# A change to a kernel

A Trainium2 kernel in raw Bass. Each change is traced through the code before it is run; then its result is given, and at the end why.

## The inputs

From the reference program:

~~~python
D_MODEL = 1024
BATCH = 1
SEQ = 256
DEPTH = 2
GRID_W = 64
CTX_LEN = 256
D_FF = ((8 * D_MODEL // 3 + 255) // 256) * 256
HALF_STEP = 0.5
N_MOD = 9
RMS_EPS = 1e-6
NEG_INF = -1e30
CONV_CH = D_MODEL // 4
CONV_K = 3
POOL_CH = D_MODEL // 4
POOL_WINDOWS = (2, 4, 8, 16)
POOL_GROUP = POOL_CH // 4
NA_HEAD_DIM = 64
NA_CH = D_MODEL // 2
NA_HEADS = NA_CH // NA_HEAD_DIM
NA_KH_MAX = 8
NA_KW = 16
NA_QC = 16
NA_KB = NA_QC + NA_KW - 1
D_MIX = CONV_CH + POOL_CH + NA_CH
OFF_B = CONV_CH
OFF_C = 2 * CONV_CH
OFF_P = 3 * CONV_CH
OFF_Q = 3 * CONV_CH + POOL_CH
OFF_K = OFF_Q + NA_CH
OFF_V = OFF_K + NA_CH
D_IN = OFF_V + NA_CH
HEAD_DIM = 64
SWA_Q_HEADS = 8
SWA_KV_HEADS = 2
SWA_WINDOW = 128
SB_HEADS = 8
SB_Q_BLOCK = 128
MOBA_HEADS = 8
MOBA_BLOCK = 256
MOBA_TOPK = 3
MOBA_Q_CHUNK = 16
BRANCH_WIDTH = 512
N_BRANCHES = 3
D_FF_2 = 2816
CONV_WIDTH = 3
ROPE_THETA = 10000.0
D_IN_2 = sum(IN_SIZES)
_drawn_inputs = setup_inputs
def setup_inputs(seed=0):
    out = dict(first_inputs(seed))
    for name, value in second_inputs(seed + 1).items():
        if name != "x":
            out[name + "_2"] = value
    return out
def setup_inputs(seed=0):
    import zlib
    import numpy as np
    out = dict(_drawn_inputs(seed))
    spreads = {}
    factors = {'b_mod': 2.696,
     'norm_g': 3.592,
     'rpb': 8.0,
     'norm_mix_2': 3.762,
     'sinks_2': 7.261,
     'norm_ffn_2': 2.798,
     'conv_b_2': 5.707,
     'norm_final_2': 2.822}
    for name, (base, spread) in spreads.items():
        noise = np.random.default_rng([zlib.crc32(name.encode()), seed]).standard_normal(out[name].shape)
        drawn = base * np.exp(spread * noise) if base else spread * noise
        out[name] = __import__('jax').numpy.asarray(drawn.astype(out[name].dtype))
    for name, factor in factors.items():
        out[name] = (out[name] * factor).astype(out[name].dtype)
    return out
~~~

## The kernel

This version passes the check below. Parts that the changes do not touch are left out, as marked.

~~~python
import concourse.bass as bass
from concourse import mybir
from contextlib import ExitStack
import numpy as np
F32 = mybir.dt.float32
F32R = mybir.dt.float32r
ALU = mybir.AluOpType
ACT = mybir.ActivationFunctionType
AX = mybir.AxisListType
P = 128
D = 1024
KD = D // P
S = 256
DEPTH = 2
DFF = 2816
FT = DFF // P
THIRDS = (8, 8, 6)
EPS = 1e-6
# ... lines 19 to 22 left out
N_QKV = 30
N_GATE = 24
SWA_TILES = 6
Y_HI = (0, 1, 16, 17, 8, 9, 10, 11)
Y_LO = (2, 3, 18, 19, 12, 13, 14, 15)
Y_ORDER = (4, 5, 6, 0, 1, 2, 3, 7)
Y_JOINT = 3
JOINT = 3
SLOTS = 4
# ... lines 32 to 65 left out
        lo, hi = np.clip(t - w // 2, 0, S), np.clip(t + w - w // 2, 0, S)
# ... lines 67 to 77 left out
        self.kind, self.n, self.k, self.width, self.source, self.start = kind, n, k, width, source, start
        self.more = more
        self.quads = more.get("quads", False)
        self.stride = 4
def build_program(nc, x, c, ctx, c_ctx, w_mod, b_mod, norm_g, ffn_w_in, ffn_w_out, w_in, conv_w, pool_w,
                  pool_scale, rpb, w_out, final_g, norm_mix_2, w_in_2, b_gate_2, sinks_2, w_branch_2,
                  w_out_2, norm_ffn_2, w_up_2, conv_w_2, conv_b_2, w_down_2, norm_final_2, consts, out):
    K = 1024
    base = 17 * K
    region = {}
# ... lines 88 to 90 left out
        region[name] = at
        at += size
    top = [at]
    def fixed(name, shape, dt, offset):
        return nc.alloc_sbuf_tensor_at(name, shape, dt, offset=offset)
    def small(name, shape, dt=F32):
        t = fixed(name, shape, dt, top[0])
        top[0] += (int(np.prod(shape[1:])) * 4 + 31) // 32 * 32
        return t
    X = fixed("X", [P, KD, 512], F32, region["x"])
    H_hi = fixed("H_hi", [P, KD, 512], F32R, region["h"])
# ... lines 102 to 104 left out
    U = fixed("U", [P, N_IN, 512], F32, region["g"])
    U_r = fixed("U_r", [P, N_IN, 512], F32R, region["g"])
    T1 = fixed("T1", [P, KD, 512], F32, region["g"])
# ... lines 108 to 116 left out
    quad_first = [fixed("quad_first0", [P, KD, QUAD], F32, region["h"]), fixed("quad_first1", [P, KD, QUAD], F32, region["h"] + 16 * K),
                  fixed("quad_first2", [P, KD, QUAD], F32, region["g"] + 24 * K)]
    X2 = fixed("X2", [P, KD, S], F32, region["x"] + 24 * K)
    gates = fixed("gates", [P, N_GATE, S], F32, region["x"])
    H2_hi = fixed("H2_hi", [P, KD, S], F32R, region["x"] + 32 * K)
# ... lines 122 to 128 stand in the diff
    O_lo = fixed("O_lo", [P, 12, S], F32R, region["mod"] + 12 * K)
    tokens_out = fixed("tokens_out", [P, 2, D], F32, region["g"] + 16 * K)
    raw = fixed("raw", [P, SLOTS, 1024], F32, region["raw"])
    w_hi = fixed("w_hi", [P, SLOTS, 1024], F32R, region["hi"])
# ... lines 133 to 138 left out
    sq = fixed("sq", [P, 2, 512], F32, region["scr"] + 8 * K)
# ... lines 140 to 142 left out
    sb_e = [fixed(f"sb_e{j}", [P, 2, 384], F32, region["scr"] + 12 * K if j == 3 else region["g"] + (30 + 3 * j) * K)
            for j in range(4)]
    k_swap = fixed("k_swap", [P, S], F32, region["bias"] + 8 * K)
    rope_t = fixed("rope_t", [P, 2, S], F32, region["bias"] + 9 * K)
# ... lines 147 to 152 stand in the diff
    neg_max = small("neg_max", [P, 16])
    row_sum = small("row_sum", [P, 16])
    row_inv = small("row_inv", [P, 16])
    sink = small("sink", [P, DEPTH * 8])
# ... lines 157 to 176 left out
    n_row_tiles = (n_rows + P - 1) // P
# ... lines 178 to 190 left out
    def vec(name, index, n=1):
        i = vec_at[name] + index
        return vecs[:, bass.ds(i, n)] if not isinstance(i, int) else vecs[:, i:i + n]
# ... lines 194 to 197 left out
    psum = nc.alloc_psum_tensor("psum", [P, 8, 512], F32)
    bank = [psum[:, b, :] for b in range(8)]
    STAT = bank[4]
# ... lines 201 to 203 left out
    def sem(name):
        return nc.alloc_semaphore(name)
# ... lines 206 to 215 left out
    acc_done = sem("acc_done")
    acc_free = sem("acc_free")
# ... lines 218 to 223 left out
    mod_ready = sem("mod_ready")
# ... lines 225 to 231 left out
    sq_done = sem("sq_done")
    sq_added = sem("sq_added")
    stat_done = sem("stat_done")
    rms_done = sem("rms_done")
# ... lines 236 to 241 stand in the diff
    h_lo_done = sem("h_lo_done")
    memset_done = sem("memset_done")
    init_t = sem("init_t")
    init_copy = sem("init_copy")
# ... lines 246 to 282 left out
    final_mul = sem("final_mul")
# ... lines 284 to 286 left out
    plan = []
# ... lines 288 to 290 left out
    splits = [0]
    GLU_TILES = 2 * DEPTH * FT
    def gemm(kind, n, k, width, source, **more):
        ph = Phase(kind, n, k, width, source, units[0], **more)
        ph.g0 = hidden[0]
        ph.gm0 = hidden[0] - GLU_TILES
        ph.h0 = splits[0] - KD
        if kind == "branch":
            ph.merge0 = 8 * ph.more["layer"]
            ph.h0 = splits[0]
            splits[0] += KD
        if kind in ("glu", "conv_glu"):
            hidden[0] += n // 2
        if ph.quads:
# ... lines 305 to 319 stand in the diff
            plan.append(("mod_read", (0, "scale")))
        plan.append(("norm", nm))
        n_norm[0] += 1
# ... lines 323 to 340 left out
    def ffn(width, w1, w2, seg, stats, conv_layer=None, quads_at=(), then_read={}):
# ... lines 342 to 349 left out
    for layer in range(DEPTH):
# ... lines 351 to 369 left out
        width = S if last else 512
# ... lines 371 to 376 left out
        plan.append(("attend", attend))
        attend["after"] = gemm("residual", KD, KD, width, plain_source(w_out[layer]), seg=layer * 3 + 1, stats=True,
                               moving="y", norm_next=n_norm[0], attend=attend)
        norm("mod", width=width, seg=layer * 3 + 2)
# ... lines 381 to 389 stand in the diff
        plan.append(("attend", dict(block=2, layer=layer, streams=1, fill=fill)))
        br = w_branch_2[layer]
# ... lines 392 to 394 left out
        gemm("residual", KD, KD, S, plain_source(w_out_2[layer]), seg=None, stats=True, moving="merged",
             norm_next=n_norm[0])
        norm("plain", gain=("norm_ffn", layer * KD))
        ffn(S, w_up_2[layer], w_down_2[layer], None, True, conv_layer=layer)
# ... lines 399 to 416 left out
        return dict(n=n, what=what, pair=pair, qt=qt, layer=layer, c0=4 * (n % 4), masked=counts["masked"],
                    swa=counts["swa"], inv=counts["inv"], first=False)
# ... lines 419 to 430 left out
        two, layer = at_["streams"] == 2, at_["layer"]
# ... lines 432 to 470 left out
        layer = at_["layer"]
# ... lines 472 to 505 left out
    for kind, ph in plan:
# ... lines 507 to 517 left out
        for what, arg in ph["items"]:
# ... lines 519 to 557 left out
    for kind, ph in plan:
# ... lines 559 to 579 left out
        ph = at_["fill"]
# ... lines 581 to 585 left out
        what, hp = j["what"], j["pair"]
# ... lines 587 to 592 left out
    def quad_weights(q0, i, half):
        if isinstance(i, int):
            layer, col = (q0 + i) // LAYER_QUADS, (q0 + i) % LAYER_QUADS * QUAD
        else:
# ... lines 597 to 602 stand in the diff
            return None
        if m == "g":
            return g_lo_done, ph.more["hidden_end"] - ph.k + k + 1
        return h_lo_done, ph.h0 + k + 1
# ... lines 607 to 619 left out
    def moving_of(ph):
        m = ph.more.get("moving", "h")
        if ph.kind in ("glu",) or (m == "h" and ph.more.get("dst") == "U"):
            return H_hi, H_lo
        if m == "g":
            return (G_hi, G_lo) if ph.more["seg"] is not None else (G2_hi, G2_lo)
        return H2_hi, H2_lo
# ... lines 627 to 655 left out
        for kind, ph in plan:
# ... lines 657 to 682 left out
    def _(act):
        def split_ahead(ph, u, i):
            t = ph.start + u + AHEAD + ph.stride * i
            slot = (ph.start + u + AHEAD) % SLOTS
            if isinstance(t, int) and t >= total:
                return
            act.wait_ge(raw_in[slot], 16 * ((ph.start + u + AHEAD) // SLOTS + 1) + 16 // SLOTS * ph.stride * i)
            at_least(act, acc_done, t - 3)
            act.activation(w_hi[:, slot, :], raw[:, slot, :], ACT.Copy).then_inc(hi_done, 1)
        act.wait_ge(init_copy, 1)
        act.wait_ge(memset_done, 3)
        for s, name in enumerate(("c", "c_ctx")):
# ... lines 695 to 700 stand in the diff
        def act_quads():
# ... lines 702 to 726 stand in the diff
                    b = (ph.start + v) % 4
                    if k == "glu":
                        step_end = ph.start + ph.stride * (i + 1)
                        if v < 2:
                            act.wait_ge(acc_done, t + 1)
                            at_least(act, acc_free, step_end - ph.stride - 2 + 2 * v)
                            act.activation(sil[:, v, 0:width], bank[b][:, 0:width], ACT.Silu).then_inc(silu_done, 1)
                        else:
                            act.wait_ge(acc_free, step_end + 2 * (v - 3))
                            act.activation(G_hi[:, 2 * i + v - 2, 0:width], g32[:, v - 2, 0:width],
                                           ACT.Copy).then_inc(g_hi_done, 1)
                    elif k == "conv_glu":
                        layer, third = ph.more["layer"], ph.more["third"]
                        if u < 2 and not first:
                            hidden_hi(ph, i - 1, u)
                        f = (0 if u < 2 else FT) + third * 8 + 2 * i + u % 2
                        g = ph.g0 + 2 * i + u % 2
                        if u == 1:
# ... lines 745 to 751 stand in the diff
                        else:
                            at_least(act, g_lo_done, g - 1)
                            dst = g32
                        act.activation(dst[:, u % 2, 0:S], bank[b][:, 0:S], ACT.Identity,
                                       scale=vec("conv_w_2", (layer * 3 + 2) * 2 * FT + f),
                                       bias=vec("conv_b_2", layer * 2 * FT + f)).then_inc(conv0_done, 1)
                    elif k == "branch" and i == 2:
                        for e in range(2):
                            f = 2 * u + e
                            act.wait_ge(merge_step, ph.merge0 + 4 + u + 1)
                            ins = act.activation(H2_hi[:, f, :], merged[:, f, :], ACT.Copy)
                        ins.then_inc(h_hi_done, 2)
            n4, left = phase_steps(ph)
# ... lines 765 to 776 left out
        def hidden_hi(ph, i, e):
            act.wait_ge(g_mul_done, ph.gm0 + 2 * i + e + 1)
            act.activation(G2_hi[:, 2 * i + e, :], g32[:, e, 0:S], ACT.Copy).then_inc(g_hi_done, 1)
        def silu_conv(ph, i, e):
            act.wait_ge(acc_free, ph.start + 4 * i + e + 1)
# ... lines 782 to 791 stand in the diff
                seg = nm["seg"]
                for k in range(KD):
                    act.wait_ge(n_mul, nm["a0"] + k + 1)
                    for s in range(width // S):
# ... lines 796 to 810 stand in the diff
            for j in range(2):
                act.activation(U[:, 4 + j, 0:w], U[:, j, 0:w], ACT.Copy,
                               scale=vec("conv_w", (layer * 3 + 1) * 2 + j)).then_inc(mix_act, 1)
        def act_pooled(mx):
            layer = mx["layer"]
            for s in range(mx["streams"]):
                act.wait_ge(mix_pe, mx["pe0"] + 2 * s + 2)
                for j in range(2):
                    act.activation(U[:, 6 + j, s * S:s * S + S], bank[4 + s][:, j * S:j * S + S], ACT.Copy,
                                   scale=vec("pool_scale", layer * 2 + j)).then_inc(mix_act, 1)
        def act_unit(at_, q, part, parts):
# ... lines 822 to 824 left out
            if part == parts - 1:
                f = ph.more["tiles"][q]
                width = ph.more["widths"][q]
                src = bank[q % 2][:, 0:width]
# ... lines 829 to 833 left out
                else:
                    act.activation(gates[:, f - N_QKV, :], src, ACT.Identity,
                                   bias=vec("b_gate", at_["layer"] * N_GATE + f - N_QKV)).then_inc(acc_free, 1)
# ... lines 837 to 901 left out
        for kind, ph in plan:
# ... lines 903 to 915 left out
    def _(dve):
        def split_ahead(ph, u, i):
            t = ph.start + u + AHEAD + ph.stride * i
            slot = (ph.start + u + AHEAD) % SLOTS
            if isinstance(t, int) and t >= total:
                return
            dve.wait_ge(hi_done, t + 1)
            dve.tensor_tensor(w_lo[:, slot, :], raw[:, slot, :], w_hi[:, slot, :].bitcast(F32),
                              ALU.subtract).then_inc(lo_done, 1)
        def dve_vectors(tile):
            dve.wait_ge(init_t, tile + 1)
            used = min(P, n_rows - tile * P)
            dve.tensor_copy(vecs[:, tile * P:tile * P + used], bank[4 + tile % 2][:, 0:used]).then_inc(init_copy, 1)
        def dve_tokens():
            for tile in range(1, n_row_tiles):
                dve_vectors(tile)
            for f in range(KD):
# ... lines 933 to 938 stand in the diff
            dve.tensor_copy(mod_rows[:, :], bank[5][:, :]).then_inc(quad_rows, 1)
        def quad_sums(q):
            flat = modv[:, :, :, :, :].rearrange("p g a k s -> p (g a k s)")
            dst = flat[:, bass.ds(8 * q, 8)].rearrange("p (u s) -> p u s", s=2)
            src = bank[7][:, :].rearrange("p (u j r) -> p u r j", j=4, r=32)[:, :, 0:2, :]
            dve.wait_ge(quad_turned, q + 1)
            dve.tensor_reduce(dst, src, AX.X, ALU.add).then_inc(quad_summed, 1)
# ... lines 946 to 955 left out
        def dve_mod(seg, part):
            layer, i = seg // 3, seg % 3
            a0, a1 = (0, 2) if part == "scale" else (2, 3)
            n = (a1 - a0) * KD
            dst = modv[:, seg, a0:a1, :, :].rearrange("p a k s -> p (a k) s")
            dve.wait_ge(quad_summed, 6 * seg + 2 * a1)
            for s in range(2):
                ins = dve.tensor_tensor(dst[:, :, s], dst[:, :, s], vec("b_mod", layer * 72 + i * 24 + a0 * KD, n), ALU.add)
# ... lines 964 to 967 left out
            if part == "scale":
                for s in range(2):
                    ins = dve.scalar_tensor_tensor(modv[:, seg, 1, :, s], modv[:, seg, 1, :, s], 1.0,
                                                   vec("norm_g", layer * 24 + i * 8, KD), ALU.add, ALU.mult)
# ... lines 972 to 987 stand in the diff
                        if v >= 2:
                            g = ph.g0 + 2 * i + v - 2
                            dve.wait_ge(acc_done, t + 1)
                            dve.wait_ge(silu_done, g + 1)
                            at_least(dve, g_lo_done, g - 1)
                            dve.tensor_tensor(g32[:, v - 2, 0:width], bank[b][:, 0:width], sil[:, v - 2, 0:width],
                                              ALU.mult).then_inc(acc_free, 2)
                    elif k == "conv_glu":
                        layer, third = ph.more["layer"], ph.more["third"]
# ... lines 997 to 1002 stand in the diff
                                                 ALU.mult, ALU.add).then_inc(conv1_done, 1)
                        dve.wait_ge(conv1_done, m + 1)
                        dve.scalar_tensor_tensor(dst[:, 2:S], bank[b][:, 0:S - 2],
                                                 vec("conv_w_2", layer * 3 * 2 * FT + f), dst[:, 2:S],
                                                 ALU.mult, ALU.add).then_inc(acc_free, 1)
                        if u >= 2:
                            dve.wait_ge(acc_free, t + 1)
# ... lines 1010 to 1012 left out
                    elif k == "residual":
                        f = 4 * i + u
                        dve.wait_ge(acc_done, t + 1)
                        if ph.more["seg"] is None:
                            dve.tensor_tensor(X2[:, f, :], bank[b][:, 0:S], X2[:, f, :], ALU.add).then_inc(acc_free, 1)
                        else:
                            for s in range(width // S):
                                cols = slice(s * S, s * S + S)
                                ins = dve.scalar_tensor_tensor(X[:, f, cols], bank[b][:, cols],
# ... lines 1022 to 1032 stand in the diff
                    elif k == "branch":
                        g = gates[:, 8 * i + 2 * u:8 * i + 2 * u + 2, :].rearrange("p f t -> p (f t)")
                        m = merged[:, 2 * u:2 * u + 2, :].rearrange("p f t -> p (f t)")
                        tmp = sil[:, u % 2, :]
                        dve.wait_ge(gate_done, 3 * ph.more["layer"] + i + 1)
                        dve.wait_ge(acc_done, t + 1)
                        if i == 0:
                            dve.tensor_tensor(m, bank[b][:, :], g, ALU.mult).then_inc(acc_free, 1)
                        else:
                            dve.tensor_tensor(tmp, bank[b][:, :], g, ALU.mult).then_inc(acc_free, 1)
                            dve.wait_ge(acc_free, t + 1)
                            dve.tensor_tensor(m, m, tmp, ALU.add).then_inc(merge_step, 1)
# ... lines 1045 to 1049 left out
            n4, left = phase_steps(ph)
            if k == "branch":
                for i in range(n4):
                    step(i, i == 0, i == n4 - 1)
            else:
# ... lines 1055 to 1089 stand in the diff
            dve.wait_ge(acc_free, mx["unit_of"][5])
            dve.tensor_tensor(U[:, 0:2, 0:w], U[:, 4:6, 0:w], U[:, 0:2, 0:w], ALU.mult).then_inc(mix_dve, 1)
            for j in range(2):
# ... lines 1093 to 1095 left out
                dve.scalar_tensor_tensor(y[:, :, 1:S], z[:, :, 0:S - 1], vec("conv_w", layer * 6 + j), y[:, :, 1:S],
                                         ALU.mult, ALU.add).then_inc(mix_dve, 1)
                dve.wait_ge(mix_dve, d0 + 2 * j + 2)
                dve.scalar_tensor_tensor(y[:, :, 0:S - 1], z[:, :, 1:S], vec("conv_w", layer * 6 + 4 + j), y[:, :, 0:S - 1],
                                         ALU.mult, ALU.add).then_inc(mix_dve, 1)
# ... lines 1101 to 1110 left out
        def dve_pooled(mx):
            w = mx["streams"] * S
            dve.wait_ge(mix_act, mx["act0"] + 2 + 2 * mx["streams"])
            src = U[:, 6:8, 0:w]
# ... lines 1115 to 1263 left out
                    dve_conv_out(at_["mixed"])
                elif what == "pooled":
                    dve_pooled(at_["mixed"])
# ... lines 1267 to 1278 stand in the diff
                dve_norm(ph)
            elif kind == "attend":
                dve_attend(ph)
        for q in range(4):
            dve.wait_ge(final_t, q + 1)
            tb, fh = q // 2, q % 2
            dve.tensor_copy(tokens_out[:, tb, fh * 512:fh * 512 + 512], bank[q][:, :]).then_inc(final_copy, 1)
    @blk.gpsimd
# ... lines 1287 to 1292 stand in the diff
        def pool_w_load(layer):
            for g in range(4):
                lo = HD * (g % 2)
                pool.dma_start(pool_bd[lo:lo + HD, g // 2, lo:lo + HD], pool_w[layer, g]).then_inc(s_small, 16)
        def bias_load(layer):
            for b in range(2):
                for h in range(8):
                    src = bass.AP(tensor=rpb.tensor, offset=rpb[layer, h].offset + (5 - b) * 31 - 48,
                                  ap=[[1, 64], [31, 6], [1, 64]])
                    pool.dma_start(bias_t[64 * b:64 * b + 64, h, :, :], src).then_inc(s_bias, 16)
# ... lines 1303 to 1305 left out
        def square_sum(r, width):
            at_least(pool, stat_done, r)
            for k in range(1, KD - 1):
                pool.wait_ge(sq_done, KD * r + k + 1)
                if k > 1:
                    pool.wait_ge(sq_added, (KD - 2) * r + k - 1)
                pool.tensor_tensor(sq_sum[:, 0:width], sq[:, 0, 0:width] if k == 1 else sq_sum[:, 0:width],
                                   sq[:, k % 2, 0:width], ALU.add).then_inc(sq_added, 1)
        def pool_gemm(ph):
            k, width = ph.kind, ph.width
            if k in ("glu", "conv_glu"):
                hi, lo = (G_hi, G_lo) if k == "glu" else (G2_hi, G2_lo)
                def step(i, first, last):
                    for e in range(2):
                        g = ph.g0 + 2 * i + e
                        pool.wait_ge(g_hi_done, g + 1)
                        pool.tensor_tensor(lo[:, 2 * i + e, 0:width], g32[:, e, 0:width],
# ... lines 1323 to 1329 stand in the diff
                        f = 2 * u + e
                        pool.wait_ge(h_hi_done, ph.h0 + 2 * u + 2)
                        pool.tensor_tensor(H2_lo[:, f, :], merged[:, f, :], H2_hi[:, f, :].bitcast(F32),
                                           ALU.subtract).then_inc(h_lo_done, 1)
        def pool_mixers(mx):
            streams = mx["streams"]
            n = [mx["pool0"]]
            def step(ins):
                ins.then_inc(mix_pool, 1)
                n[0] += 1
                pool.wait_ge(mix_pool, n[0])
            pool.wait_ge(acc_free, mx["unit_of"][7])
            pool.wait_ge(s_tables, 16)
            for s in range(streams):
# ... lines 1344 to 1348 left out
                src, dst = pool_a, pool_b
                for g, (left, right, lo_, hi_) in enumerate(((1, 0, 1, 280), (1, 1, 2, 279), (2, 2, 4, 277), (4, 4, 8, 272))):
# ... lines 1351 to 1355 left out
                    src, dst = dst, src
                step(pool.tensor_tensor(pool_c[:, s, :, :], pool_c[:, s, :, :], U[:, 6:8, a:a + S], ALU.subtract))
                assert n[0] == mx["q_pool"][s]
        def pool_rope(r):
            w, t0 = len(r["tiles"]), r["tiles"][0]
            cos = table("cos").unsqueeze(1).to_broadcast([P, w, S])
            pool.wait_ge(rope_pe, r["r"] + 1)
# ... lines 1363 to 1376 stand in the diff
            elif kind == "gemm" and ph.kind != "fill":
                pool_gemm(ph)
            elif kind == "norm":
# ... lines 1380 to 1394 left out
    def _(pe):
# ... lines 1396 to 1443 left out
        def y_product(ph, o, slot, k, start, stop):
            wh, wl = (w[:, slot, k * P:k * P + P] for w in (w_hi, w_lo))
            xh, xl = U_r[:, Y_HI[k], 0:ph.width], U_r[:, Y_LO[k], 0:ph.width]
            pe.matmul(o[:, 0:ph.width], wh, xh, start=start, stop=False)
# ... lines 1448 to 1462 stand in the diff
                    v = u
                    b_w = b
# ... lines 1465 to 1468 left out
                    joint = first and ph.kind != "branch" and moving_wait(ph, 0) and m in ("h", "g", "merged")
                    if joint and u == 0:
                        pe.wait_ge(lo_done, t + JOINT)
                        if m == "g":
                            pe.wait_ge(acc_free, ph.start - (2 if ph.more["seg"] is not None else 1))
# ... lines 1474 to 1476 left out
                                    [(v, k) for k in range(kk - 2, kk) for v in range(JOINT)]
                        else:
# ... lines 1479 to 1485 stand in the diff
                            pe.matmul(o, wh, xh[:, k, 0:width], start=k == 0, stop=False)
                            pe.matmul(o, wl, xh[:, k, 0:width], start=False, stop=False)
                            ins = pe.matmul(o, wh, xl[:, k, 0:width], start=False, stop=k == kk - 1)
                            if k == kk - 1:
                                ins.then_inc(acc_done, 1)
# ... lines 1491 to 1501 left out
                    if ph.kind == "branch":
                        for half in range(2):
                            for k in range(kk):
# ... lines 1505 to 1509 left out
                                ins = pe.matmul(o, wh, xl[:, 4 * i + k, :], start=False, stop=k == kk - 1)
                    elif m == "y":
                        for k in range(kk):
# ... lines 1513 to 1519 stand in the diff
                            pe.matmul(o, wh, xh[:, k, 0:width], start=k == 0, stop=False)
                            pe.matmul(o, wl, xh[:, k, 0:width], start=False, stop=False)
                            ins = pe.matmul(o, wh, xl[:, k, 0:width], start=False, stop=k == kk - 1)
                    ins.then_inc(acc_done, 1)
            n4, left = phase_steps(ph)
# ... lines 1525 to 1537 stand in the diff
            for tb in range(width // P):
                pe.matmul(STAT[:, tb:tb + 1], sq_sum[:, tb * P:tb * P + P], ones[:, 0:1], start=tb == 0, stop=False)
            pe.wait_ge(sq_done, KD * (r + 1))
            for tb in range(width // P):
# ... lines 1542 to 1551 stand in the diff
                for q in range(4):
                    tb, fh = q // 2, q % 2
                    pe.wait_ge(final_mul, KD + KD)
# ... lines 1555 to 1566 left out
        def pe_mix_step(at_, k):
# ... lines 1568 to 1574 left out
            first, last = k == Y_ORDER[0], k == Y_ORDER[-1]
# ... lines 1576 to 1757 left out
        for kind, ph in plan:
# ... lines 1759 to 1789 left out
~~~

## The check

Each version is built for the chip and then run in the instruction-level simulator with its race detector on. The run must end, and the outputs must be finite and agree with the reference within bounds. A version can fail by a data race, a semaphore race, a deadlock, NaN or inf, wrong values, a read of memory that it has not written, or a refusal by the build. The simulator fills memory that was never written with NaN and refuses most reads of bytes that still belong to an earlier tile.

## Change 1, to the kernel above

~~~diff
--- before.py
+++ after.py
@@ -122,7 +122,10 @@
     H2_lo = fixed("H2_lo", [P, KD, S], F32R, region["x"] + 40 * K)
     U2 = fixed("U2", [P, N_QKV, S], F32, region["g"])
     merged = fixed("merged", [P, KD, S], F32, region["g"] + 30 * K)
-    T2 = fixed("T2", [P, KD, S], F32, region["g"])
+    T2 = fixed("T2", [P, KD, S], F32, region["g"] + 30 * K)
+    XG_hi = fixed("XG_hi", [P, KD, S], F32R, region["mod"])
+    XG_lo = fixed("XG_lo", [P, KD, S], F32R, region["mod"] + 8 * K)
+    spread_copy = fixed("spread_copy", [P, S], F32, region["bias"] + 10 * K)
     G2_hi = fixed("G2_hi", [P, 8, S], F32R, region["g"])
     G2_lo = fixed("G2_lo", [P, 8, S], F32R, region["g"] + 8 * K)
     O_hi = fixed("O_hi", [P, 12, S], F32R, region["mod"])
@@ -147,6 +150,8 @@
     const = small("const", [P, CONSTS.shape[1]])
     ones = small("ones", [P, P])
     eps = small("eps", [P, 1])
+    eps2 = small("eps2", [P, 1])
+    gain2 = small("gain2", [P, KD])
     rstd_tok = small("rstd_tok", [P, 4])
     warm = small("warm", [P, 5 + 8 * DEPTH])
     modv = small("modv", [P, 6, 3, KD, 2])
@@ -236,6 +241,12 @@
     rstd_done = sem("rstd_done")
     diag_done = sem("diag_done")
     rstd_spread = sem("rstd_spread")
+    xg_hi = sem("xg_hi")
+    xg_lo = sem("xg_lo")
+    gain_done = sem("gain_done")
+    stat_mixed = sem("stat_mixed")
+    rs_done = sem("rs_done")
+    rs_copied = sem("rs_copied")
     n_mul = sem("n_mul")
     n_aff = sem("n_aff")
     h_hi_done = sem("h_hi_done")
@@ -305,15 +316,28 @@
             ph.quad0 = quads[0]
             quads[0] += n // 4
         units[0] += n
+        if plan and plan[-1][0] == "norm" and plan[-1][1]["kind"] in ("plain", "double"):
+            ph.more["raw_first"] = nm = plan[-1][1]
+            nm["next"] = ph
         plan.append(("gemm", ph))
         return ph
     n_norm = [0]
     affines = [0]
+    shifts = [0]
+    raws = [0]
+    rs_count = [0]
     def norm(kind, **more):
-        nm = dict(kind=kind, r=n_norm[0], h0=splits[0], a0=affines[0], **more)
-        if kind in ("mod", "plain"):
+        nm = dict(kind=kind, r=n_norm[0], h0=splits[0], a0=affines[0], f0=shifts[0], x0=raws[0], rs0=rs_count[0], **more)
+        if kind != "final":
             splits[0] += KD
             affines[0] += KD
+            if kind == "mod":
+                shifts[0] += KD
+            else:
+                raws[0] += KD
+                rs_count[0] += 4 * (more["gain"][0] == "norm_ffn")
+                before = [ph for what, ph in plan if what == "gemm"][-1]
+                before.more["raw_split"] = nm
         plan.append(("norm_stats", nm))
         if more.get("ahead"):
             plan.append(("quads", None))
@@ -381,9 +405,8 @@
         ffn(width, ffn_w_in[layer, 1], ffn_w_out[layer, 1], layer * 3 + 2, True,
             quads_at=() if last else (("glu", 0), ("glu", 1), ("glu", 2)),
             then_read={} if last else {0: ((2, "gate"),), 2: ((3, "scale"), (3, "gate"))})
-    norm("renorm", gain=("final_g", 0))
     for layer in range(DEPTH):
-        norm("plain", gain=("norm_mix", layer * KD))
+        norm("double" if layer == 0 else "plain", gain=("norm_mix", layer * KD))
         gemm("store", SWA_TILES, KD, S, plain_source(w_in_2[layer]), moving="h", dst="U2", f0=0)
         fill = gemm("fill", N_QKV - SWA_TILES + N_GATE, KD, S, plain_source(w_in_2[layer], SWA_TILES * P), moving="h", dst="U2",
                     tiles=tuple(range(SWA_TILES, N_QKV + N_GATE)), widths=(S,) * (N_QKV - SWA_TILES + N_GATE), layer=layer)
@@ -597,6 +620,14 @@
             layer = (q0 + 1) // LAYER_QUADS
             col = (q0 - layer * LAYER_QUADS) * QUAD + i * QUAD
         return kpc(w_mod[layer])[:, 4 * half:4 * half + 4, bass.ds(col, QUAD)]
+    def gain_of(nm, k):
+        if nm["kind"] == "double":
+            return gain2[:, k:k + 1]
+        return vec(nm["gain"][0], nm["gain"][1] + k)
+    def spread_of(nm):
+        return STAT[:, S:2 * S] if nm["kind"] == "double" else STAT[:, 0:S]
+    def stat_width(nm):
+        return 512 if nm["kind"] == "double" else nm.get("width", S)
     def moving_wait(ph, k):
         m = ph.more.get("moving", "h")
         if ph.kind == "branch" or m == "y":
@@ -695,6 +726,7 @@
             ins = act.activation(c_pad[:, :, s], vec(name, 0, KD), ACT.Silu)
         ins.then_inc(c_ready, 1)
         def act_tokens():
+            act.activation(warm[:, 0:1], eps[:, 0:1], ACT.Sqrt)
             for f in range(KD):
                 act.wait_ge(init_copy, f + n_row_tiles + 1)
                 square(0, f, X[:, f, :])
@@ -702,25 +734,37 @@
             for t in range(AHEAD):
                 act.wait_ge(raw_in[t], 16)
                 act.activation(w_hi[:, t, :], raw[:, t, :], ACT.Copy).then_inc(hi_done, 1)
-        def square(r, k, src):
+        def square(r, k, src, gain=None):
             if isinstance(k, int):
                 at_least(act, sq_added, (KD - 2) * r + (k - 2 if k > 2 else k // 2))
                 if k == 1:
                     at_least(act, stat_done, r)
             else:
                 act.wait_ge(sq_added, k + (KD - 2) * r - 2)
-            act.activation(sq[:, k % 2, 0:src.shape[-1]], src, ACT.Square).then_inc(sq_done, 1)
+            ins = act.activation(sq[:, k % 2, 0:src.shape[-1]], src, ACT.Square)
+            if gain is not None:
+                ins = act.activation(sq[:, k % 2, S:2 * S], src, ACT.Square, scale=gain)
+            ins.then_inc(sq_done, 1)
         def act_gemm(ph):
             k = ph.kind
             squares = k == "residual" and ph.more["stats"]
             def square_after(f):
                 act.wait_ge(acc_free, ph.start + f + 1)
-                square(ph.more["norm_next"], f, X[:, f, 0:ph.width] if ph.more["seg"] is not None else X2[:, f, :])
+                src = X[:, f, 0:ph.width] if ph.more["seg"] is not None else X2[:, f, :]
+                nm = ph.more.get("raw_split")
+                square(ph.more["norm_next"], f, src, vec("final_g", f) if nm and nm["kind"] == "double" else None)
+                if nm:
+                    if nm["kind"] == "double":
+                        act.wait_ge(gain_done, 1)
+                    act.activation(XG_hi[:, f, :], src, ACT.Copy, scale=gain_of(nm, f)).then_inc(xg_hi, 1)
             width = ph.width
+            if squares:
+                act.activation(warm[:, ph.more["norm_next"]:ph.more["norm_next"] + 1], eps[:, 0:1], ACT.Sqrt)
             def step(i, first, last, n_units=ph.stride):
                 for u in range(n_units):
                     t = ph.start + u + ph.stride * i
-                    split_ahead(ph, u, i)
+                    if not (first and u == 0 and "raw_first" in ph.more):
+                        split_ahead(ph, u, i)
                     if squares and not (first and u == 0):
                         square_after(4 * i + u - 1)
                     v = u
@@ -745,7 +789,10 @@
                             silu_conv(ph, i, 0)
                         if u == 2:
                             silu_conv(ph, i, 1)
-                        act.wait_ge(acc_done, t + 1)
+                        if first and "raw_first" in ph.more:
+                            act.wait_ge(rs_done, ph.more["raw_first"]["rs0"] + u + 1)
+                        else:
+                            act.wait_ge(acc_done, t + 1)
                         if u < 2:
                             at_least(act, g_mul_done, g - GLU_TILES - 1)
                             dst = sil
@@ -782,10 +829,15 @@
             act.activation(sil[:, e, 0:S], sil[:, e, 0:S], ACT.Silu).then_inc(silu_done, 1)
         def act_norm_stats(nm):
             r, width = nm["r"], nm.get("width", S)
-            act.activation(warm[:, r:r + 1], eps[:, 0:1], ACT.Sqrt)
+            if "next" in nm:
+                split_ahead(nm["next"], 0, 0)
             act.wait_ge(stat_done, r + 1)
-            act.activation(rstd_tok[:, 0:width // P], STAT[:, 0:width // P], ACT.Sqrt, scale=1.0 / D, bias=eps[:, 0:1]) \
-               .then_inc(rms_done, 1)
+            if nm["kind"] == "double":
+                act.wait_ge(stat_mixed, 1)
+            ins = act.activation(rstd_tok[:, 0:width // P], STAT[:, 0:width // P], ACT.Sqrt, scale=1.0 / D, bias=eps[:, 0:1])
+            if nm["kind"] == "double":
+                ins = act.activation(rstd_tok[:, 2:4], rstd_tok[:, 2:4], ACT.Sqrt, scale=1.0 / D, bias=eps2[:, 0:1])
+            ins.then_inc(rms_done, 1)
         def act_norm(nm):
             r, width = nm["r"], nm.get("width", S)
             if nm["kind"] == "mod":
@@ -796,15 +848,10 @@
                         ins = act.activation(T1[:, k, s * S:s * S + S], T1[:, k, s * S:s * S + S], ACT.Identity,
                                              scale=modv[:, seg, 1, k, s:s + 1], bias=modv[:, seg, 0, k, s:s + 1])
                     ins.then_inc(n_aff, 1)
-            elif nm["kind"] == "plain":
-                name, at0 = nm["gain"]
+            elif nm["kind"] in ("plain", "double"):
                 for k in range(KD):
                     act.wait_ge(n_mul, nm["a0"] + k + 1)
-                    act.activation(T2[:, k, :], T2[:, k, :], ACT.Copy, scale=vec(name, at0 + k)).then_inc(n_aff, 1)
-            elif nm["kind"] == "renorm":
-                for k in range(KD):
-                    act.wait_ge(final_mul, k + 1)
-                    square(r + 1, k, X2[:, k, :])
+                    act.activation(H2_hi[:, k, :], T2[:, k, :], ACT.Copy).then_inc(h_hi_done, 1)
         def act_conv(mx):
             layer, w = mx["layer"], mx["streams"] * S
             act.wait_ge(mix_dve, mx["dve0"] + 1)
@@ -933,6 +980,9 @@
                 dve.wait_ge(init_t, n_row_tiles + f + 1)
                 dve.tensor_copy(X[:, f, :], bank[f % 4][:, :]).then_inc(init_copy, 1)
         dve_vectors(0)
+        def dve_gains():
+            dve.wait_ge(init_copy, n_row_tiles)
+            dve.tensor_tensor(gain2[:, :], vec("final_g", 0, KD), vec("norm_mix", 0, KD), ALU.mult).then_inc(gain_done, 1)
         def quad_to_rows(q):
             dve.wait_ge(quad_pe, 2 * q + 2)
             at_least(dve, quad_turned, q)
@@ -972,16 +1022,41 @@
             elif i != 1:
                 ins = dve.tensor_scalar(modv[:, seg, 2, :, :], modv[:, seg, 2, :, :], 0.5, None, ALU.mult)
             ins.then_inc(mod_ready, 1)
+        def m_of(ph):
+            return ph.more.get("moving", "h")
+        def spread_raw(ph, u):
+            nm = ph.more["raw_first"]
+            o = bank[(ph.start + u) % 4][:, 0:S]
+            dve.wait_ge(acc_done, ph.start + u + 1)
+            dve.tensor_tensor(o, o, spread_copy[:, :], ALU.mult).then_inc(rs_done, 1)
+        def raw_low(ph, f):
+            nm = ph.more["raw_split"]
+            src = X[:, f, 0:S] if nm["kind"] == "double" else X2[:, f, :]
+            dve.wait_ge(xg_hi, nm["x0"] + f + 1)
+            if nm["kind"] == "double":
+                dve.wait_ge(gain_done, 1)
+            dve.scalar_tensor_tensor(XG_lo[:, f, :], src, gain_of(nm, f), XG_hi[:, f, :].bitcast(F32), ALU.mult, ALU.subtract) \
+               .then_inc(xg_lo, 1)
         def dve_gemm(ph):
             k, width = ph.kind, ph.width
+            nm_first = ph.more.get("raw_first")
+            if nm_first:
+                dve.wait_ge(rs_copied, nm_first["x0"] // KD + 1)
             if k == "residual":
                 dve.wait_ge(acc_free, ph.start)
+                if m_of(ph) == "merged":
+                    dve.wait_ge(final_mul, KD)
                 if ph.more["seg"] is not None:
                     dve.wait_ge(mod_ready, 2 * ph.more["seg"] + 2)
             def step(i, first, last, n_units=ph.stride):
+                raw = first and nm_first is not None
+                if raw and k == "conv_glu":
+                    for u in range(3):
+                        spread_raw(ph, u)
                 for u in range(n_units):
                     t = ph.start + u + ph.stride * i
-                    split_ahead(ph, u, i)
+                    if not (raw and u == 0):
+                        split_ahead(ph, u, i)
                     v = u
                     b = (ph.start + v) % 4
                     if k == "glu":
@@ -997,6 +1072,8 @@
                         f = (0 if u < 2 else FT) + third * 8 + 2 * i + u % 2
                         dst = (sil if u < 2 else g32)[:, u % 2, 0:S]
                         m = 2 * ph.gm0 + 4 * i + u
+                        if raw and u == 3:
+                            spread_raw(ph, u)
                         dve.wait_ge(conv0_done, m + 1)
                         dve.scalar_tensor_tensor(dst[:, 1:S], bank[b][:, 0:S - 1],
                                                  vec("conv_w_2", (layer * 3 + 1) * 2 * FT + f), dst[:, 1:S],
@@ -1022,11 +1099,15 @@
                                                                modv[:, ph.more["seg"], 2, f, s:s + 1], X[:, f, cols],
                                                                ALU.mult, ALU.add)
                             ins.then_inc(acc_free, 1)
+                        if "raw_split" in ph.more and not (first and u == 0):
+                            raw_low(ph, f - 1)
                     elif k == "store":
                         f = ph.more["f0"] + 4 * i + u
                         dst = U if ph.more["dst"] == "U" else U2
                         dve.wait_ge(acc_done, t + 1)
-                        if first and ph.more.get("scale_first"):
+                        if raw:
+                            dve.tensor_tensor(dst[:, f, 0:width], bank[b][:, 0:width], spread_copy[:, :], ALU.mult).then_inc(acc_free, 1)
+                        elif first and ph.more.get("scale_first"):
                             dve.tensor_scalar(dst[:, f, 0:width], bank[b][:, 0:width], SCALE, None, ALU.mult).then_inc(acc_free, 1)
                         else:
                             dve.tensor_copy(dst[:, f, 0:width], bank[b][:, 0:width]).then_inc(acc_free, 1)
@@ -1055,35 +1136,53 @@
                 repeat(dve, n4, step)
             if left:
                 step(n4, False, True, left)
+            if "raw_split" in ph.more:
+                raw_low(ph, KD - 1)
         def dve_norm_stats(nm):
-            r, width, kind = nm["r"], nm.get("width", S), nm["kind"]
+            r, width = nm["r"], stat_width(nm)
+            if "next" in nm:
+                split_ahead(nm["next"], 0, 0)
+            if nm["kind"] == "double":
+                dve.wait_ge(stat_done, r + 1)
+                dve.tensor_scalar(rstd_tok[:, 2:4], STAT[:, 0:2], EPS, None, ALU.mult).then_inc(rstd_done, 1)
+                dve.wait_ge(rstd_done, r + 1)
+                dve.tensor_tensor(rstd_tok[:, 2:4], rstd_tok[:, 2:4], STAT[:, 2:4], ALU.add).then_inc(stat_mixed, 1)
+            doubled = 1 if "double" in seen_kinds or nm["kind"] == "double" else 0
+            seen_kinds.append(nm["kind"])
             dve.wait_ge(rms_done, r + 1)
             dve.reciprocal(rstd_tok[:, 0:width // P], rstd_tok[:, 0:width // P]).then_inc(rstd_done, 1)
-            dve.wait_ge(rstd_done, r + 1)
+            dve.wait_ge(rstd_done, r + 1 + doubled)
             for tb in range(width // P):
                 ins = dve.tensor_scalar(rstd_diag[:, tb, :], ident, rstd_tok[:, tb:tb + 1], None, ALU.mult)
             ins.then_inc(diag_done, 1)
         def dve_norm(nm):
             r, width, kind = nm["r"], nm.get("width", S), nm["kind"]
             dve.wait_ge(rstd_spread, r + 1)
-            if kind in ("mod", "plain"):
-                src, dst, hi = (X, T1, H_hi) if kind == "mod" else (X2, T2, H2_hi)
-                if kind == "mod":
-                    dve.wait_ge(mod_ready, 2 * nm["seg"] + 1)
-                m0 = nm["a0"]
+            if kind == "mod":
+                dve.wait_ge(mod_ready, 2 * nm["seg"] + 1)
+                m0 = nm["f0"]
                 for k in range(KD + 2):
                     if k < KD:
-                        dve.tensor_tensor(dst[:, k, 0:width], src[:, k, 0:width], STAT[:, 0:width], ALU.mult) \
+                        dve.tensor_tensor(T1[:, k, 0:width], X[:, k, 0:width], STAT[:, 0:width], ALU.mult) \
                            .then_inc(n_mul, 1)
                     if k >= 2:
                         dve.wait_ge(n_aff, m0 + k - 1)
-                        dve.tensor_copy(hi[:, k - 2, 0:width], dst[:, k - 2, 0:width]).then_inc(h_hi_done, 1)
-            else:
+                        dve.tensor_copy(H_hi[:, k - 2, 0:width], T1[:, k - 2, 0:width]).then_inc(h_hi_done, 1)
+            elif kind == "final":
                 name, at0 = nm["gain"]
                 for k in range(KD):
-                    src, dst = (X, X2) if kind == "renorm" else (X2, T2)
-                    dve.scalar_tensor_tensor(dst[:, k, :], src[:, k, 0:S], vec(name, at0 + k), STAT[:, 0:S],
+                    dve.scalar_tensor_tensor(T2[:, k, :], X2[:, k, :], vec(name, at0 + k), STAT[:, 0:S],
                                              ALU.mult, ALU.mult).then_inc(final_mul, 1)
+            else:
+                dve.tensor_copy(spread_copy[:, :], spread_of(nm)).then_inc(rs_copied, 1)
+                for k in range(KD):
+                    src = X[:, k, 0:S] if kind == "double" else X2[:, k, :]
+                    dve.scalar_tensor_tensor(T2[:, k, :], src, gain_of(nm, k), spread_of(nm), ALU.mult, ALU.mult).then_inc(n_mul, 1)
+        def dve_renorm():
+            for k in range(KD):
+                dve.scalar_tensor_tensor(X2[:, k, :], X[:, k, 0:S], vec("final_g", k), STAT[:, 0:S],
+                                         ALU.mult, ALU.mult).then_inc(final_mul, 1)
+        seen_kinds = []
         def dve_conv_in(mx):
             layer, streams = mx["layer"], mx["streams"]
             w, d0 = streams * S, mx["dve0"]
@@ -1267,12 +1366,15 @@
         for kind, ph in plan:
             if kind == "tokens":
                 dve_tokens()
+                dve_gains()
             elif kind == "quads":
                 dve_quads()
             elif kind == "mod_read":
                 dve_mod(*ph)
             elif kind == "gemm" and ph.kind != "fill":
                 dve_gemm(ph)
+                if "raw_first" in ph.more and ph.more["raw_first"]["kind"] == "double":
+                    dve_renorm()
             elif kind == "norm_stats":
                 dve_norm_stats(ph)
             elif kind == "norm":
@@ -1287,6 +1389,7 @@
     def _(pool):
         pool.memset(ones[:, :], 1.0)
         pool.memset(eps[:, :], EPS)
+        pool.memset(eps2[:, :], EPS * EPS)
         pool.memset(c_pad[:, :, :], 0.0)
         pool.memset(pool_bd[:, :, :], 0.0).then_inc(memset_done, 3)
         pool.dma_start(sink[:, :], sinks_2.rearrange("l h -> (l h)").partition_broadcast(P)).then_inc(s_small, 16)
@@ -1323,7 +1426,8 @@
                                            hi[:, 2 * i + e, 0:width].bitcast(F32), ALU.subtract).then_inc(g_lo_done, 1)
                 repeat(pool, phase_steps(ph)[0], step)
             elif k == "residual" and ph.more["stats"]:
-                square_sum(ph.more["norm_next"], width)
+                nm = ph.more.get("raw_split")
+                square_sum(ph.more["norm_next"], stat_width(nm) if nm else width)
             elif k == "branch":
                 for u in range(4):
                     for e in range(2):
@@ -1363,14 +1467,12 @@
             pool.tensor_tensor(U2[:, t0:t0 + w, :], U2[:, t0:t0 + w, :], cos, ALU.mult).then_inc(rope_pool, 1)
         def pool_norm(nm):
             kind, width = nm["kind"], nm.get("width", S)
-            if kind in ("mod", "plain"):
+            if kind != "final":
                 src, hi, lo = (T1, H_hi, H_lo) if kind == "mod" else (T2, H2_hi, H2_lo)
                 for k in range(KD):
                     pool.wait_ge(h_hi_done, nm["h0"] + k + 1)
                     pool.tensor_tensor(lo[:, k, 0:width], src[:, k, 0:width], hi[:, k, 0:width].bitcast(F32),
                                        ALU.subtract).then_inc(h_lo_done, 1)
-            elif kind == "renorm":
-                square_sum(nm["r"] + 1, S)
         for kind, ph in plan:
             if kind == "tokens":
                 square_sum(0, 512)
@@ -1448,15 +1550,18 @@
             pe.matmul(o[:, 0:ph.width], wl, xh, start=False, stop=False)
             return pe.matmul(o[:, 0:ph.width], wh, xl, start=False, stop=stop)
         def pe_gemm(ph):
-            if ph.kind == "branch":
-                xh, xl = O_hi, O_lo
-            elif ph.more.get("moving") != "y":
-                xh, xl = moving_of(ph)
             width, kk = ph.width, ph.k
             m = ph.more.get("moving", "h")
             if ph.kind == "branch":
                 pe.wait_ge(o_done, ph.more["outs"])
             def step(i, first, last, n_units=ph.stride):
+                raw = ph.more.get("raw_first") if first else None
+                if ph.kind == "branch":
+                    xh, xl = O_hi, O_lo
+                elif raw:
+                    xh, xl = XG_hi, XG_lo
+                elif m != "y":
+                    xh, xl = moving_of(ph)
                 for u in range(n_units):
                     t = ph.start + u + ph.stride * i
                     b = (ph.start + u) % 4
@@ -1479,7 +1584,13 @@
                             at_least(pe, acc_free, ph.start - (1 if m == "merged" else 0))
                             order = [(v, k) for k in range(kk) for v in range(JOINT)]
                         for v, k in order:
-                            if v == 0:
+                            if raw and v == 0:
+                                if k == 2:
+                                    pe_stats(raw)
+                                if k == 5:
+                                    pe_spread(raw)
+                                pe.wait_ge(xg_lo, raw["x0"] + k + 1)
+                            elif v == 0:
                                 pe.wait_ge(*moving_wait(ph, k))
                             wh, wl = (w[:, (b + v) % 4, k * P:k * P + P] for w in (w_hi, w_lo))
                             o = bank[(b + v) % 4][:, 0:width]
@@ -1513,7 +1624,7 @@
                             ins = y_product(ph, bank[b], b_w, k, k == 0, k == kk - 1)
                     else:
                         for k in range(kk):
-                            if first and v == 0 and moving_wait(ph, k):
+                            if v == 0 and (first and moving_wait(ph, k) or after_raw(ph, i)):
                                 pe.wait_ge(*moving_wait(ph, k))
                             wh, wl = w_hi[:, b_w, k * P:k * P + P], w_lo[:, b_w, k * P:k * P + P]
                             o = bank[b][:, 0:width]
@@ -1525,13 +1636,20 @@
             if ph.kind == "branch":
                 for i in range(n4):
                     step(i, i == 0, i == n4 - 1)
+            elif "raw_first" in ph.more and n4 > 2:
+                step(0, True, False)
+                step(1, False, False)
+                with pe.Fori(2, n4) as i:
+                    step(i, False, False)
             else:
                 repeat(pe, n4, step)
             if left:
                 step(n4, False, True, left)
+        def after_raw(ph, i):
+            return "raw_first" in ph.more and isinstance(i, int) and i == 1
         spread_read = []
-        def pe_norm_stats(nm):
-            r, width = nm["r"], nm.get("width", S)
+        def pe_stats(nm):
+            r, width = nm["r"], stat_width(nm)
             if spread_read:
                 pe.wait_ge(*spread_read[-1])
             pe.wait_ge(sq_added, (KD - 2) * (r + 1))
@@ -1542,10 +1660,19 @@
                 ins = pe.matmul(STAT[:, tb:tb + 1], sq[:, 1, tb * P:tb * P + P], ones[:, 0:1], start=False,
                                 stop=tb == width // P - 1)
             ins.then_inc(stat_done, 1)
+        def pe_spread(nm):
+            r, width = nm["r"], stat_width(nm)
             pe.wait_ge(diag_done, r + 1)
             pe.matmul(STAT[:, 0:width], ones[:, :], rstd_diag[:, 0:width // P, :], start=True, stop=True) \
               .then_inc(rstd_spread, 1)
-            spread_read.append((n_mul, nm["a0"] + KD) if nm["kind"] in ("mod", "plain") else (final_mul, KD))
+            if nm["kind"] == "mod":
+                spread_read.append((n_mul, nm["a0"] + KD))
+            elif nm["kind"] != "final":
+                spread_read.append((acc_free, nm["next"].start + 4))
+        def pe_norm_stats(nm):
+            if "next" not in nm:
+                pe_stats(nm)
+                pe_spread(nm)
         def pe_norm(nm):
             if nm["kind"] == "final":
                 pe.wait_ge(acc_free, total)
~~~

### Trace

1. Hunks in order.
   - T2 moves to g+30K. XG_hi/XG_lo are placed at mod+0 and mod+8K, spread_copy at bias+10K; eps2 and gain2 are added.
   - Six semaphores are new: xg_hi, xg_lo, gain_done, stat_mixed, rs_done, rs_copied.
   - The plan links "raw_first", "next" and "raw_split"; renorm is folded into kind "double", with counters f0, x0, rs0.
   - ACT: a second square at columns S:2S, XG_hi, a moved split_ahead, a second Sqrt, and H2_hi by Copy.
   - DVE: gain2, raw_low, spread_raw, a mixed statistic, spread_copy, and dve_renorm after the store phase.
   - Pool: an eps2 memset and a wider square_sum.
   - PE: the first step of a raw phase reads XG; statistics and spread run at k=2 and k=5; the loop is peeled; spread_read waits on acc_free.

2. Does the algebra of "double" hold? STAT columns 0:2 are S1 = sum of x², columns 2:4 are S2 = sum of (g·x)². DVE forms EPS·S1+S2, and ACT takes sqrt of that/D + eps2. The old pair gives r1·r2 = 1/sqrt(S2/D + eps·S1/D + eps²), and eps2 is EPS·EPS. Four diagonal blocks spread to 512 columns: 0:256 is r1, 256:512 is r1·r2. `spread_of` takes S:2S and dve_renorm takes 0:S, so both agree.

3. Are all 512 columns of sq written? `square` writes 0:256 from src (the last residual has width S) and S:2S with `scale=gain`; the increment rides the second write on the FIFO ScalarE queue. `stat_width` gives 512 to square_sum and pe_stats alike.

4. Semaphore counts. Norms before double give r increments of rstd_done. Double adds one at the EPS product, waited as r+1, and one at the reciprocal, waited as r+1+1. Later norms keep `doubled` = 1 through seen_kinds. n_aff comes only from mod norms, and its wait uses f0. rs0 is 0 and 4 for the two norm_ffn phases, matching four spread_raw calls each. xg_hi and xg_lo count from x0 = 0, 8, 16, 24. h_hi_done now comes from ACT for raw norms, but ACT first waits for n_mul from DVE, after DVE's last mod increment. The counts balance.

5. Can PE deadlock inside the joint loop? k=0 needs xg_lo x0+1, which follows residual tile 0. At k=2 pe_stats needs all sq_done and sq_added; ACT issues its eighth square at the end of act_gemm, so PE is not needed. At k=5 diag_done needs stat_done, rms_done and DVE. Both split_ahead calls for u=0 moved before these waits; ACT's needs only weights and finished earlier tiles. DVE finishes raw_low(7) once ACT has written XG_hi[7]. No cycle appears.

6. First conv_glu step. DVE scales units 0 to 2 in place, then ACT waits `rs_done, rs0+u+1`. At u=3 DVE first performs split_ahead, then spread_raw(3). ACT's u=3 split needs acc_done start+3, already reached, and precedes its rs_done wait. DVE reads the scaled bank only after conv0_done from ACT, so its same-engine write is ordered through rs_done. The multiply has one PSUM and one SBUF input and an fp32 output, which the Trainium skill's PSUM page allows.

7. Does step 1 meet H2 unfinished? Store has 6 tiles: n4=1, left=2, so the remainder enters with i=1 and `after_raw` waits h_lo_done for every k. The first conv_glu third has 16 tiles: n4=4, with step 1 peeled and Fori from 2. Unit 3 of step 0 uses XG, complete after k=7.

8. Overlaps. T2 spans g+30K to g+38K. U2 is 30 KiB at g, so the first store tiles cannot overwrite T2 while Pool still reads it. sb_e0, sb_e1 and sb_e2 share those bytes, but the fill follows the h_lo_done waits of step 1. XG shares bytes with O, whose branch matmuls precede the residual on PE in program order. Other users of mod in block one are left out.

9. spread_copy spans bias+10K to 11K, and rope_t is 2 KiB at bias+9K: a real overlap with rope_t's second half. The last DVE read of spread_copy at the store precedes that tile's acc_free; rope work on those tiles comes later. The next write of spread_copy is at norm_ffn, after attention. Rope's own lines are left out, but the data dependency on U2 gives the order.

10. Symbolic index: residual loops may run f as a loop value, and `gain2[:, k:k+1]` slices with it, whereas `vec` uses `bass.ds`. Does the build refuse it? The helper `repeat` is not printed. No refusal can be shown.

11. X, X2 and STAT after the store. dve_renorm reads X and STAT[:,0:S] once the store tiles are done. gates covers X, and ACT writes gates only in fill units f >= 30, after 24 QKV units beside attention work. X2's consumer waits `final_mul, KD`. The STAT reservation is (acc_free, next.start+4), which covers dve_norm's T2 reads but not dve_renorm's. Does a rope or score matmul write bank 4 before renorm ends? The attention's bank numbers and PE waits are left out, so the question stays open. The later statistics come after the residual that waits for final_mul.

12. Bank 4 inside the norm: DVE forms the mix before ACT reads it (`stat_mixed`), the spread waits for diag_done, and PE meanwhile writes banks chosen modulo 4. No collision there.

13. gain2 is written after init_copy, and both raw users wait gain_done. eps2 precedes the memset that signals memset_done, which ACT awaits. The warm Sqrt indices stay in range, as one norm was removed.

14. Weighing: values, counts and waits close on the printed lines. The riskiest new access is dve_renorm's late read of bank 4; its next printed writer, pe_stats, is held back by final_mul through the merged residual. An unseen attention write is the main doubt, with the symbolic gain2 slice second. The forecast is a pass.

Verdict before the run: it passes the check (chance of passing: 64 in 100).

### Result

The version passed the check. It also gave the right result on a Trainium2 chip.

## Why change 1 passed

A near version failed with a data race:

~~~text
PsumBankConflict: PSUM bank conflict (core 0): Activation READ(psum) and the earlier DVE READ(psum) both use PSUM bank 4, partitions 0-31, and nothing orders them: the earlier instruction is DVE instruction #1056 and engine Activation is only synchronized with DVE instructions through #1052.
[cut]
~~~

From that version to this one:

~~~diff
--- before.py
+++ after.py
@@ -833,7 +833,8 @@
                 split_ahead(nm["next"], 0, 0)
             act.wait_ge(stat_done, r + 1)
+            if nm["kind"] == "double":
+                act.wait_ge(stat_mixed, 1)
             ins = act.activation(rstd_tok[:, 0:width // P], STAT[:, 0:width // P], ACT.Sqrt, scale=1.0 / D, bias=eps[:, 0:1])
             if nm["kind"] == "double":
-                act.wait_ge(stat_mixed, 1)
                 ins = act.activation(rstd_tok[:, 2:4], rstd_tok[:, 2:4], ACT.Sqrt, scale=1.0 / D, bias=eps2[:, 0:1])
             ins.then_inc(rms_done, 1)
~~~

STAT is bank 4. For the "double" norm, DVE reads it twice with the matrix engine already done: `dve.tensor_scalar(rstd_tok[:, 2:4], STAT[:, 0:2], EPS, ...)`, then `dve.tensor_tensor(rstd_tok[:, 2:4], rstd_tok[:, 2:4], STAT[:, 2:4], ALU.add).then_inc(stat_mixed, 1)`. ACT's first Sqrt reads `STAT[:, 0:width // P]`, two columns of the same bank. ACT's first Sqrt needs only `stat_done` for its data, so nothing in the data makes ACT wait for DVE's two reads.

In this version `act.wait_ge(stat_mixed, 1)` stands before that first Sqrt. The increment rides DVE's last read before the reciprocal, and the `rstd_done` wait orders the earlier read before it, so both are finished. The next DVE step waits for `rms_done`, and reads no PSUM.

The near version put the wait only before the second Sqrt, which reads `rstd_tok`. That served the value but left ACT's bank read free to meet DVE's. The message names Activation READ and DVE READ on bank 4, partitions 0-31; since the two versions differ only in where that wait stands, the ACT read is the first Sqrt and the DVE read is one of the two reads above. The Trainium skill's PSUM page states the rule: two engines on one bank and quadrant collide, read against read included, whatever the columns.

The trace in hindsight. The forecast was right. Step 12 came nearest to the deciding point: it cites `stat_mixed`, but only as ordering the mixed value before ACT reads it. It does not separate ACT's own read of `STAT[:, 0:width // P]` from DVE's two reads, so its "No collision there" lacks that reason. Step 14 named `dve_renorm` as riskiest instead.

The result shows that the build accepts this kernel's slices of step 10, though not that any of them used a loop value, and it settles step 11's doubt for this simulated run. Step 6's "acc_done start+3" rests on `AHEAD`, whose value is left out. Steps 5, 8 and 9 lean in part on left-out lines.

To carry over. When a change makes a second engine read a PSUM bank that another already reads, put the wait before the first bank access, even if both only read and touch different columns. A wait placed at the use of the computed value may come too late.
